# Hybrid recurrent and differential-attention block with top-4 mixture of experts

A Trainium2 kernel in raw Bass, and a series of changes to it. Each change is traced through the code, then its result is given.

The kernel normalises 256 tokens, runs a gated linear recurrence and an eight-head differential attention, merges the two branches, and then runs a routed expert layer and a final normalisation. Five engine programs run side by side and are ordered only by counting semaphores; PE writes eight PSUM banks, and ACT and DVE copy results out of them into SBUF tiles, many of which are slots of one `arena`. The attention part is a software pipeline of 12 steps in which PE computes the scores of one head, turns the weights of the head before it and multiplies the values of the one before that. The expert part is a runtime loop over 32 to 47 jobs of 64 token slots: PE gathers rows, makes the gate and up products in `bank[0]` and `bank[1]`, turns the activation through `bank[0]`, makes the down product in `bank[3]`, and scatters it into banks 4 to 7. Waits in that loop compare a semaphore with an expression in the job number `j`.

## The inputs

The reference program's inputs, by name, type and shape:

~~~text
x: float32 [1, 256, 1024]
norm_mix_g: float32 [1, 1024]
w_in: float32 [1, 1024, 7168]
conv_w: float32 [1, 4, 1024]
conv_b: float32 [1, 1024]
w_rg_a: float32 [1, 16, 64, 64]
b_rg_a: float32 [1, 16, 64]
w_rg_x: float32 [1, 16, 64, 64]
b_rg_x: float32 [1, 16, 64]
lru_lambda: float32 [1, 1024]
diff_lambda_q1: float32 [1, 64]
diff_lambda_k1: float32 [1, 64]
diff_lambda_q2: float32 [1, 64]
diff_lambda_k2: float32 [1, 64]
subln_g: float32 [1, 128]
rel_bias_table: float32 [32, 8]
w_proj_rnn: float32 [1, 1024, 1024]
w_proj_att: float32 [1, 1024, 1024]
w_out: float32 [1, 1024, 1024]
norm_ffn_g: float32 [1, 1024]
w_router: float32 [1, 1024, 32]
b_router: float32 [1, 32]
w_gate_e: float32 [1, 32, 1024, 1024]
b_gate_e: float32 [1, 32, 1024]
w_up_e: float32 [1, 32, 1024, 1024]
b_up_e: float32 [1, 32, 1024]
w_down_e: float32 [1, 32, 1024, 1024]
b_down_e: float32 [1, 32, 1024]
norm_final_g: float32 [1024]
~~~

## The kernel

This version passes the check below. Parts that the changes do not touch are left out, as marked.

~~~python
import math
from contextlib import ExitStack
import numpy as np
import concourse.bass as bass
from concourse import mybir
F32 = mybir.dt.float32
I32 = mybir.dt.int32
ALU = mybir.AluOpType
ACT = mybir.ActivationFunctionType
AX_X = mybir.AxisListType.X
P = 128
D = 1024
KC = D // P
T = 256
TT = T // P
H = 8
HD = 64
VD = 128
RB = 64
NBUCKET = 32
NE = 32
TOPK = 4
JB = 64
JOBS = 48
CH = 512
NQ = 4
DIFFS = 384
EPS = 1e-6
NEG = -1e30
LIMIT = 7.0
SWIGLU_ALPHA = 1.702
RGLRU_C = 8.0
LAM_INIT = 0.8 - 0.6 * math.exp(-0.3 * 0)
GELU_A = 0.044715
GELU_B = math.sqrt(2.0 / math.pi)
V_NORM, V_CONVW, V_CONVB, V_BA, V_BX, V_LAM, V_SUB = 0, 8, 40, 48, 56, 64, 72
NV = 73
MIX = ["xr", "v", "q", "k", "gr", "g0", "g1"]
COLUMN = {"xr": 0, "gr": D, "q": 2 * D, "k": 3 * D, "v": 4 * D, "g0": 5 * D, "g1": 6 * D}
STREAM = [(m, c) for m in MIX + ["prnn", "patt", "out"] for c in range(D // CH)]
UNITS = [(m, c, b) for m, c in STREAM for b in range(2)]
def unit(name, n=0):
    return [i for i, (m, _, _) in enumerate(UNITS) if m == name][n]
# ... lines 44 to 56 left out
SIGNALS = """x_loaded vectors_loaded block_diagonals_cleared block_diagonals_loaded onehot_loaded
rel_loaded lambda_vectors_loaded bias_vector_stored bias_tile_loaded router_loaded norm_rows_loaded
bias_rows_loaded x_again_loaded out_stored
identity_ready constants_ready query_zeros_ready bias_rows_cleared job_tiles_cleared
x_squared x_std x_normed vectors_turned vectors_ready norm_turned norm_ready bias_vector_done
bias_vector_ready lambda_sums_ready lambda_exps_ready lambda_ready softplus_in softplus_exp
softplus_ready conv_ready gates_done gates_out gates_ready decay_ready multiplier_in
multiplier_ready scan_ready gelu_square gelu_in gelu_tanh rnn_ready
scores_done scores_ready exps_done weights_ready weights_turned weights_out head_done head_out
heads_squared heads_summed heads_ms heads_std att_ready merged mixed
unit_done unit_out projection_out chunk_used
# ... lines 68 to 71 left out
JOB_SIGNALS = """selection gathered gather_out gather_turned input expert_onehot gate_done gate_clamped
sigmoid up_done up_clamped product activation weighted_selection scatter_turned scatter_ready
activation_turned activation_out down_done output_out scattered""".split()
def hybrid_block(nc, A, out):
    with ExitStack() as ctx:
        def sb(name, shape, dt=F32):
            return ctx.enter_context(nc.sbuf_tensor(name, shape, dt))
        def sem(name):
            return ctx.enter_context(nc.semaphore(name))
        WG = sb("w_gate_sb", [P, KC, D])
        WU = sb("w_up_sb", [P, KC, D])
        WD = sb("w_down_sb", [P, KC, D])
        wst = WD[:, :, :].rearrange("p a n -> p (a n)").rearrange("p (s k n) -> p s k n", s=2, k=KC)
        arena = sb("arena", [P, 12, 2048])
        def tile(n, a=KC, off=0, size=2048):
            return arena[:, n, off:off + size].rearrange("p (a b) -> p a b", a=a)
        hT = tile(0)
        hn = tile(1, TT)
        oT = tile(1)
        xrT = tile(2)
        xcT = tile(3)
# ... lines 93 to 97 left out
        blkd = tile(7, 16)
        qz = [tile(7), tile(8)]
        osq = tile(7)
        orr = tile(8)
        kT = tile(9)
        yaT = tile(9)
        vS = tile(10, TT)
        x2 = tile(10, TT)
        tb = tile(11)
# ... lines 107 to 123 left out
        def rt(off, *shape):
            ap = arena[:, 11, off:off + math.prod(shape)]
            return ap.rearrange("p (a b) -> p a b", a=shape[0]) if len(shape) == 2 else ap
# ... lines 127 to 152 left out
        wm = sb("wm", [P, 384])
        wT = sb("wT", [P, 384])
        st = sb("st", [P, 2, 12])
        jobi = sb("jobi", [1, 64], I32)
        bank = [ctx.enter_context(nc.psum_tensor(f"bank{i}", [P, 512], F32)) for i in range(8)]
        def halves(ps):
            return ps[:, :].rearrange("p (a b) -> p a b", a=2)
        def quarters(ps):
            return ps[:, :].rearrange("p (a b) -> p a b", a=4)
        head_size = P * (DIFFS + 1)
        scratch = nc.dram_tensor("bias_scratch", (H, head_size), F32, kind="Internal").ap()
# ... lines 164 to 169 left out
        W_EXP = {"gate": (A["w_gate_e"], WG), "up": (A["w_up_e"], WU), "down": (A["w_down_e"], WD)}
        def broadcast(a, shape):
            return bass.AP(a.tensor, a.offset, [[0, P], [1, shape]])
        block = ctx.enter_context(nc.Block())
        @block.sync
        def _(eng):
# ... lines 176 to 185 left out
            def chunk(i):
                m, c = STREAM[i]
                if m in COLUMN:
                    w, col = A["w_in"][0], COLUMN[m] + c * CH
                else:
                    w, col = A[{"prnn": "w_proj_rnn", "patt": "w_proj_att", "out": "w_out"}[m]][0], c * CH
                if i >= 2:
                    eng.wait_ge(s["chunk_used"], i - 1)
                eng.dma_start(wst[:, i % 2], w[:, col:col + CH].rearrange("(k p) n -> p k n", p=P)
                              ).then_inc(chunk_loaded[i % 2], 16)
# ... lines 196 to 218 left out
            def expert_load(m, q, expert):
                w, place = W_EXP[m]
                rows = D // NQ
                src = w[0][expert, q * rows:(q + 1) * rows, :].rearrange("a (k p) n -> p (a k) n", p=P)
                eng.dma_start(place[:, q * KC // NQ:(q + 1) * KC // NQ, :], src).then_inc(loaded[m][q], 16)
            first_late = STREAM.index(("gr", 0))
            for i in range(3, len(STREAM)):
# ... lines 226 to 229 left out
                if i == STREAM.index(("prnn", 1)):
                    eng.dma_start(g2row, broadcast(A["norm_ffn_g"], D)).then_inc(s["norm_rows_loaded"], 16)
                    eng.dma_start(gfrow, broadcast(A["norm_final_g"], D)).then_inc(s["norm_rows_loaded"], 16)
                    eng.wait_ge(s["head_done"], H)
                    for t in range(TT):
                        eng.dma_start(x2[:, t, :], A["x"][0, t * P:(t + 1) * P, :]).then_inc(s["x_again_loaded"], 16)
# ... lines 236 to 243 left out
            eng.wait_ge(s["job_table_ready"], 1)
            jobs = eng.value_load(jobi[0:1, JOBS:JOBS + 1], min_val=NE, max_val=JOBS - 1)
            with eng.Fori(1, jobs) as j:
                expert = eng.value_load(jobi[0:1, bass.ds(j, 1)], min_val=0, max_val=NE - 1)
                for m in ("gate", "up", "down"):
# ... lines 249 to 256 left out
        def _(eng):
            eng.memset(ident[:, :], 0.0).then_inc(s["identity_ready"], 1)
            eng.wait_ge(s["identity_ready"], 1)
            eng.affine_select(out=ident[:, :], in_=ident[:, :], compare_op=ALU.not_equal, fill=1.0, base=0,
                              pattern=[[-1, P]], channel_multiplier=1).then_inc(s["identity_ready"], 1)
            eng.wait_ge(s["identity_ready"], 2)
            eng.memset(rel[NBUCKET:NBUCKET + 1, :], NEG).then_inc(s["constants_ready"], 1)
            eng.wait_ge(s["constants_ready"], 1)
            eng.memset(blkd[:, :, :], 0.0).then_inc(s["block_diagonals_cleared"], 1)
            eng.wait_ge(s["block_diagonals_cleared"], 1)
            eng.memset(ones[:, :], 1.0).then_inc(s["constants_ready"], 1)
            eng.wait_ge(s["constants_ready"], 2)
            eng.iota(iota_slot[:, :].rearrange("p (a b) -> p a b", a=2), [[0, 2], [1, JB]], base=0,
                     channel_multiplier=0, allow_small_or_imprecise_dtypes=True).then_inc(s["constants_ready"], 1)
            eng.wait_ge(s["constants_ready"], 3)
            eng.iota(iota_job[:, :], [[1, JOBS]], base=0, channel_multiplier=0,
                     allow_small_or_imprecise_dtypes=True).then_inc(s["constants_ready"], 1)
            eng.wait_ge(s["constants_ready"], 4)
            eng.iota(ecol[:, :], [[1, 1]], base=0, channel_multiplier=1,
                     allow_small_or_imprecise_dtypes=True).then_inc(s["constants_ready"], 1)
            eng.wait_ge(s["constants_ready"], 5)
            eng.memset(tri[:, :], 1.0).then_inc(s["constants_ready"], 1)
            eng.wait_ge(s["constants_ready"], 6)
            eng.affine_select(out=tri[:, :], in_=tri[:, :], compare_op=ALU.is_ge, fill=0.0, base=0,
                              pattern=[[1, NE]], channel_multiplier=-1).then_inc(s["constants_ready"], 1)
            eng.wait_ge(s["constants_ready"], 7)
            eng.wait_ge(s["gates_done"], KC)
            eng.memset(qz[0][HD:P, :, :], 0.0).then_inc(s["query_zeros_ready"], 1)
            eng.wait_ge(s["query_zeros_ready"], 1)
            eng.memset(qz[1][0:HD, :, :], 0.0).then_inc(s["query_zeros_ready"], 1)
            eng.wait_ge(s["unit_done"], unit("prnn", 3) + 1)
            eng.memset(brow[:, :, :], 0.0).then_inc(s["bias_rows_cleared"], 1)
            eng.wait_ge(s["merged"], 4)
            eng.memset(swz[:, :, :, :], 0.0).then_inc(s["job_tiles_cleared"], 1)
            eng.wait_ge(s["job_tiles_cleared"], 1)
            eng.memset(ohj, 0.0).then_inc(s["job_tiles_cleared"], 1)
        @block.scalar
        def _(eng):
            eng.wait_ge(s["x_loaded"], 16 * TT)
            for t in range(TT):
                eng.activation(tile(2 + t)[:, 0:4, :].rearrange("p a b -> p (a b)"), hn[:, t, :], ACT.Square,
                               accum_out=small[:, t:t + 1]).then_inc(s["x_squared"], 1)
            eng.wait_ge(s["x_std"], 1)
            eng.activation(small[:, 4:6], small[:, 2:4], ACT.Sqrt).then_inc(s["x_std"], 1)
            eng.wait_ge(s["vectors_ready"], 1)
            for n in range(4):
                eng.wait_ge(s["norm_turned"], n + 1)
                for c in (2 * n, 2 * n + 1):
                    eng.activation(hT[:, c, :], bank[2 + n][:, (c % 2) * T:(c % 2 + 1) * T], ACT.Copy,
                                   scale=pvT[:, V_NORM + c:V_NORM + c + 1]).then_inc(s["norm_ready"], 1)
            eng.wait_ge(s["softplus_in"], 1)
# ... lines 308 to 310 left out
            def unit_out(u):
                m, c, b = UNITS[u]
                ps = bank[u % 2]
                f = 4 * c + 2 * b
                eng.wait_ge(s["unit_done"], u + 1)
                if m == "v":
                    ins = eng.activation(vS[:, b, c * CH:(c + 1) * CH], ps[:, :], ACT.Copy)
                elif m == "q":
                    eng.wait_ge(s["query_zeros_ready"], 2)
                    eng.activation(qz[0][0:HD, f:f + 2, :], halves(ps)[0:HD], ACT.Copy, scale=HD ** -0.5)
                    ins = eng.activation(qz[1][HD:P, f:f + 2, :], halves(ps)[HD:P], ACT.Copy, scale=HD ** -0.5)
                elif m in ("g0", "g1"):
                    ins = eng.activation((iT if m == "g0" else rT)[:, f:f + 2, :], halves(ps), ACT.Tanh, scale=0.5)
                else:
                    if m == "gr":
                        eng.wait_ge(s["scan_ready"], 1)
                    ins = eng.activation({"xr": xrT, "k": kT, "gr": xrT}[m][:, f:f + 2, :], halves(ps), ACT.Copy)
                ins.then_inc(s["unit_out"], 1)
            for u in range(unit("xr"), unit("v", 3) + 1):
# ... lines 330 to 356 left out
            def exps(h):
                b = h % 2
                eng.wait_ge(s["scores_ready"], h + 1)
                for n, (o, w) in enumerate(((0, 256), (256, 256), (512, 128), (640, 128))):
                    eng.activation(sc[:, b, o:o + w], sc[:, b, o:o + w], ACT.Exp, bias=st[:, b, n:n + 1],
                                   accum_out=st[:, b, 4 + n:5 + n]).then_inc(s["exps_done"], 1)
            def weights_out(h):
                if h >= 1:
                    eng.wait_ge(s["head_done"], h)
                eng.wait_ge(s["weights_turned"], h + 1)
                eng.activation(wT[:, :], bank[5][:, 0:384], ACT.Copy).then_inc(s["weights_out"], 1)
            def head_out(h):
                eng.wait_ge(s["head_done"], h + 1)
                eng.activation(oT[:, h, :], bank[6][:, 0:T], ACT.Copy
                               ).then_inc(s["head_out"], 1)
            for step in range(12):
                unit_out(unit("gr") + step)
                if step < H:
                    exps(step)
                if 1 <= step <= H:
                    weights_out(step - 1)
                if 2 <= step <= H + 1:
                    head_out(step - 2)
                if step == 4:
                    eng.wait_ge(s["unit_out"], unit("gr", 3) + 1)
                    eng.activation(xcT[:, :, :], xrT[:, :, :], ACT.Square).then_inc(s["gelu_square"], 1)
                if step == 7:
                    eng.wait_ge(s["gelu_in"], 1)
                    eng.activation(xcT[:, :, :], xcT[:, :, :], ACT.Tanh, scale=GELU_B).then_inc(s["gelu_tanh"], 1)
            eng.wait_ge(s["head_out"], H)
            eng.activation(osq[:, :, :], oT[:, :, :], ACT.Square).then_inc(s["heads_squared"], 1)
            eng.wait_ge(s["heads_ms"], 4)
            eng.activation(orr[:, :, :], orr[:, :, :], ACT.Sqrt).then_inc(s["heads_std"], 1)
            def squares(half, whole):
                eng.activation(junk, x2[:, 0, :], ACT.Square, accum_out=small[:, 0:1]).then_inc(half, 1)
                eng.wait_ge(half, 1)
                eng.activation(junk, x2[:, 1, :], ACT.Square, accum_out=small[:, 1:2]).then_inc(whole, 1)
            eng.wait_ge(s["mixed"], 4)
            squares(s["mixed_half_squared"], s["mixed_squared"])
            eng.wait_ge(s["mixed_ms"], 1)
            eng.activation(small[:, 4:6], small[:, 2:4], ACT.Sqrt).then_inc(s["mixed_std"], 1)
            for n in range(4):
                eng.wait_ge(s["ffn_turned"], n + 1)
                eng.activation(hfT[:, 2 * n:2 * n + 2, :], halves(bank[n]), ACT.Copy).then_inc(s["ffn_turned_out"], 1)
            eng.wait_ge(s["top_ready"], 1)
            for t in range(TT):
                eng.activation(r_exp[:, t, :], r_log[:, t, :], ACT.Exp, bias=r_nmx[:, t:t + 1]
                               ).then_inc(s["route_exps"], 1)
            eng.wait_ge(s["route_turned"], 1)
            eng.activation(r_tabT, bank[2][0:NE, :], ACT.Copy).then_inc(s["route_out"], 1)
            eng.wait_ge(job["gathered"], 1)
            eng.activation(xg, bank[2][:, :], ACT.Copy).then_inc(job["gather_out"], 1)
            eng.wait_ge(job["gather_turned"], 1)
            eng.activation(xgT, quarters(bank[2]), ACT.Copy).then_inc(job["input"], 1)
            eng.wait_ge(s["job_table_ready"], 1)
            jobs = eng.value_load(jobi[0:1, JOBS:JOBS + 1], min_val=NE, max_val=JOBS - 1)
            with eng.Fori(0, jobs) as j:
                eng.wait_ge(job["activation"], j)
                eng.wait_ge(job["gate_clamped"], j + 1)
                eng.activation(sg, gm, ACT.Sigmoid, scale=SWIGLU_ALPHA).then_inc(job["sigmoid"], 1)
                eng.wait_ge(job["gathered"], j + 2)
                eng.activation(xg, bank[2][:, :], ACT.Copy).then_inc(job["gather_out"], 1)
                eng.wait_ge(job["scattered"], j)
                eng.wait_ge(job["scatter_turned"], j + 1)
                turned = bank[3][:, 0:TT * P].rearrange("p (t n) -> p t n", t=TT)
                eng.activation(swz[0:JB, 0], turned[0:JB], ACT.Copy)
                eng.activation(swz[JB:P, 1], turned[JB:P], ACT.Copy).then_inc(job["scatter_ready"], 1)
                eng.wait_ge(job["up_done"], j + 1)
                eng.wait_ge(job["gather_turned"], j + 2)
                eng.activation(xgT, quarters(bank[2]), ACT.Copy).then_inc(job["input"], 1)
                eng.wait_ge(job["activation_turned"], j + 1)
                eng.activation(avT, quarters(bank[0]), ACT.Copy).then_inc(job["activation_out"], 1)
                eng.wait_ge(job["down_done"], j + 1)
                eng.activation(ys, bank[3][:, :], ACT.Copy).then_inc(job["output_out"], 1)
            eng.wait_ge(s["result_ready"], 4)
            squares(s["result_half_squared"], s["result_squared"])
            eng.wait_ge(s["result_ms"], 1)
            eng.activation(small[:, 4:6], small[:, 2:4], ACT.Sqrt).then_inc(s["result_std"], 1)
        @block.vector
        def _(eng):
            count = [0]
            def link(ins):
                count[0] += 1
                ins.then_inc(dve_order, 1)
                eng.wait_ge(dve_order, count[0])
# ... lines 442 to 483 left out
                    def tap(w):
                        return pvT[:, V_CONVW + w * KC + c:V_CONVW + w * KC + c + 1]
# ... lines 486 to 502 left out
                                     op0=ALU.mult, op1=ALU.mult).then_inc(s["multiplier_in"], 1)
            eng.wait_ge(s["multiplier_ready"], 1)
            link(eng.tensor_tensor(iT[:, :, :], iT[:, :, :], rT[:, :, :], ALU.mult))
            for c in range(KC):
                ins = eng.tensor_tensor_scan(yrT[:, c, :], xrT[:, c, :], iT[:, c, :], 0.0, ALU.mult, ALU.add)
            ins.then_inc(s["scan_ready"], 1)
            def scores_in(h):
                b = h % 2
                eng.wait_ge(s["scores_done"], h + 1)
                s1 = sc[:, b, 0:512].rearrange("p (n k) -> p n k", n=2)
                s0 = sc[:, b, 512:768].rearrange("p (n k) -> p n k", n=2)
                ps0 = bank[4][:, 0:T].rearrange("p (n k) -> p n k", n=2)
                if h == 0:
                    eng.wait_ge(s["bias_tile_loaded"], 16)
                link(eng.tensor_tensor(s1, halves(bank[2 + b]), tb[:, h:h + 1, :].to_broadcast([P, 2, T]), ALU.add))
                link(eng.tensor_tensor(s0, ps0, tb[:, h:h + 1, P:T].to_broadcast([P, 2, P]), ALU.add))
                eng.tensor_reduce(st[:, b, 8:10], s1, AX_X, ALU.max)
                link(eng.tensor_reduce(st[:, b, 10:12], s0, AX_X, ALU.max))
                eng.tensor_scalar(st[:, b, 0:4], st[:, b, 8:12], -1.0, None, ALU.mult
                                  ).then_inc(s["scores_ready"], 1)
            def weights_in(h):
                b = h % 2
                eng.wait_ge(s["exps_done"], 4 * (h + 1))
# ... lines 526 to 552 left out
            def gated(u):
                m, c, b = UNITS[u]
                f = 4 * c + 2 * b
                g = iT if m == "prnn" else rT
                eng.wait_ge(s["unit_done"], u + 1)
                ins = eng.scalar_tensor_tensor(out=g[:, f:f + 2, :], in0=g[:, f:f + 2, :], scalar=1.0,
                                               in1=halves(bank[u % 2]), op0=ALU.add, op1=ALU.mult)
                ins.then_inc(s["projection_out"], 1)
                if m == "patt":
                    eng.wait_ge(s["projection_out"], u + 1 - unit("prnn"))
                    eng.tensor_tensor(iT[:, f:f + 2, :], iT[:, f:f + 2, :], rT[:, f:f + 2, :], ALU.add
                                      ).then_inc(s["merged"], 1)
# ... lines 565 to 567 left out
            for n in range(4):
                eng.tensor_scalar(orr[:, 2 * n:2 * n + 2, :], halves(bank[2 + n]), 1.0 / VD, EPS, ALU.mult, ALU.add
                                  ).then_inc(s["heads_ms"], 1)
            gated(unit("prnn", 1))
            eng.wait_ge(s["heads_std"], 1)
            link(eng.reciprocal(orr[:, :, :], orr[:, :, :]))
            eng.scalar_tensor_tensor(out=yaT[:, :, :], in0=oT[:, :, :], scalar=lam[:, 6:7], in1=orr[:, :, :],
                                     op0=ALU.mult, op1=ALU.mult).then_inc(s["att_ready"], 1)
            for u in range(unit("prnn", 2), unit("patt", 3) + 1):
# ... lines 577 to 584 left out
            def inverse_rms(squared, ms, std):
                eng.wait_ge(squared, 1)
                eng.tensor_scalar(small[:, 2:4], small[:, 0:2], 1.0 / D, EPS, ALU.mult, ALU.add).then_inc(ms, 1)
                eng.wait_ge(std, 1)
                link(eng.reciprocal(small[:, 6:8], small[:, 4:6]))
# ... lines 590 to 638 left out
            link(eng.tensor_scalar(owork, more, ends, None, ALU.is_lt))
            eng.wait_ge(s["job_tiles_cleared"], 2)
            eng.tensor_copy(ohj[0:NE, 0:NE], ident[0:NE, 0:NE])
            eng.memset(block64[:, 0:NE], 0.0)
# ... lines 643 to 648 left out
            eng.tensor_copy(arena[:, 4, 1024:1024 + 2 * TT * JOBS], bank[0][:, 0:2 * TT * JOBS]
                            ).then_inc(s["job_columns_ready"], 1)
            eng.tensor_copy(jobi[0:1, 0:JOBS], bank[0][0:1, 256:256 + JOBS])
            eng.tensor_scalar(jobi[0:1, JOBS:JOBS + 1], bank[0][0:1, 256 + JOBS:257 + JOBS], float(NE), None,
                              ALU.add).then_inc(s["job_table_ready"], 1)
            def select(n):
                for t in range(TT):
                    ins = eng.tensor_scalar(sel[:, t, :], iota_slot[:, 0:JB], jcol[:, t, n], None, ALU.is_equal)
                ins.then_inc(job["selection"], 1)
            def expert_onehot(n):
                eng.tensor_scalar(ohb, ones[:, 0:JB], ohj[:, n], None, ALU.mult).then_inc(job["expert_onehot"], 1)
            eng.wait_ge(s["job_columns_ready"], 1)
            select(slice(0, 1))
            expert_onehot(slice(0, 1))
            eng.wait_ge(s["job_table_ready"], 1)
            jobs = eng.value_load(jobi[0:1, JOBS:JOBS + 1], min_val=NE, max_val=JOBS - 1)
            with eng.Fori(0, jobs) as j:
                eng.wait_ge(job["gathered"], j + 1)
                select(bass.ds(j + 1, 1))
                eng.wait_ge(job["scatter_turned"], j)
                for t in range(TT):
                    ins = eng.tensor_scalar(selw[:, t, :], iota_slot[:, :], jcol[:, t, bass.ds(j, 1)],
                                            gcol[:, t, bass.ds(j, 1)], ALU.is_equal, ALU.mult)
                ins.then_inc(job["weighted_selection"], 1)
                eng.wait_ge(job["gate_done"], j + 1)
                eng.tensor_scalar(gm, bank[0][:, :], LIMIT, None, ALU.min).then_inc(job["gate_clamped"], 1)
                eng.wait_ge(job["up_done"], j + 1)
                eng.tensor_scalar(uc, bank[1][:, :], LIMIT, -LIMIT, ALU.min, ALU.max).then_inc(job["up_clamped"], 1)
                eng.wait_ge(job["gate_clamped"], j + 1)
                eng.wait_ge(job["up_clamped"], j + 1)
                eng.scalar_tensor_tensor(out=uc, in0=uc, scalar=1.0, in1=gm, op0=ALU.add, op1=ALU.mult
                                         ).then_inc(job["product"], 1)
                eng.wait_ge(job["product"], j + 1)
                eng.wait_ge(job["sigmoid"], j + 1)
                eng.wait_ge(job["activation_turned"], j)
                eng.tensor_tensor(av, uc, sg, ALU.mult).then_inc(job["activation"], 1)
                expert_onehot(bass.ds(j + 1, 1))
            eng.wait_ge(job["scattered"], jobs)
            for t in range(TT):
                for h in range(2):
                    part = x2[:, t, h * CH:(h + 1) * CH]
                    eng.tensor_tensor(part, bank[4 + 2 * t + h][:, :], part, ALU.add).then_inc(s["result_ready"], 1)
            inverse_rms(s["result_squared"], s["result_ms"], s["result_std"])
            for t in range(TT):
                eng.scalar_tensor_tensor(out=h2[:, t, :], in0=x2[:, t, :], scalar=small[:, 6 + t:7 + t], in1=gfrow,
                                         op0=ALU.mult, op1=ALU.mult).then_inc(s["fin"], 1)
        @block.tensor
        def _(eng):
            eng.wait_ge(s["identity_ready"], 2)
            eng.wait_ge(s["vectors_loaded"], 16 * 7)
            eng.transpose(bank[7][:, 0:NV], pv[:, :], ident[0:NV, 0:NV]).then_inc(s["vectors_turned"], 1)
            eng.wait_ge(s["constants_ready"], 1)
            eng.wait_ge(s["rel_loaded"], 16)
            eng.wait_ge(s["onehot_loaded"], 16)
            eng.matmul(bank[6][0:H, 0:DIFFS], rel[:, :], onehot, start=True, stop=True
                       ).then_inc(s["bias_vector_done"], 1)
            def turn(src, banks, ready, turned):
                for n in range(4):
                    for c in (2 * n, 2 * n + 1):
                        for t in range(TT):
                            if n == 0 and c == 0:
                                eng.wait_ge(ready, t + 1)
                            ins = eng.transpose(bank[banks[n]][:, (c % 2) * T + t * P:(c % 2) * T + (t + 1) * P],
                                                src[:, t, c * P:(c + 1) * P], ident[:, :])
                    ins.then_inc(turned, 1)
            turn(hn, (2, 3, 4, 5), s["x_normed"], s["norm_turned"])
            eng.wait_ge(s["norm_ready"], KC)
            def product(u, rhs=None, lhsT=None):
                m, c, b = UNITS[u]
                i = u // 2
                if b == 0:
                    eng.wait_ge(chunk_loaded[i % 2], 16 * (i // 2 + 1))
                if u >= 2:
                    if u - 2 < unit("prnn"):
                        eng.wait_ge(s["unit_out"], u - 1)
                    elif u - 2 < unit("out"):
                        eng.wait_ge(s["projection_out"], u - 1 - unit("prnn"))
                    else:
                        eng.wait_ge(s["mixed"], u - 1 - unit("out"))
                w = wst[:, i % 2]
                ps = bank[u % 2]
                if rhs is not None:
                    for n in range(2):
                        for k in range(KC):
                            ins = eng.matmul(ps[:, n * T:(n + 1) * T], w[:, k, (2 * b + n) * P:(2 * b + n + 1) * P],
                                             rhs[:, k, :], start=(k == 0), stop=(k == KC - 1))
                else:
                    for k in range(KC):
                        ins = eng.matmul(ps[:, :], lhsT[:, k, b * P:(b + 1) * P], w[:, k, :],
                                         start=(k == 0), stop=(k == KC - 1))
                ins.then_inc(s["unit_done"], 1)
                if b == 1:
                    eng.wait_ge(s["unit_done"], u + 1)
                    eng.sem_inc(s["chunk_used"], 1)
            for n in range(4):
                product(unit("xr") + n, rhs=hT)
# ... lines 745 to 747 left out
            for n in range(KC):
# ... lines 749 to 751 left out
                for b in range(2):
                    g, c = n // 4, 2 * (n % 4) + b
                    ins = eng.matmul(bank[2 + n % 6][:, b * T:(b + 1) * T], blkd[:, g * KC + c, :], xcT[:, c, :],
                                     start=True, stop=True)
                ins.then_inc(s["gates_done"], 1)
            for n in range(4):
                product(unit("q") + n, rhs=hT)
            for n in range(4):
                product(unit("k") + n, rhs=hT)
            eng.wait_ge(s["gates_out"], KC)
            def scores(h):
                if h == 0:
                    eng.wait_ge(s["unit_out"], unit("k", 3) + 1)
                if h >= 1:
                    eng.wait_ge(s["scores_ready"], h)
                for n in range(2):
                    eng.matmul(bank[2 + h % 2][:, n * T:(n + 1) * T], qz[n][:, h, P:T], kT[:, h, :],
                               start=True, stop=True)
                for n in range(2):
                    ins = eng.matmul(bank[4][:, n * P:(n + 1) * P], qz[n][:, h, 0:P], kT[:, h, 0:P], start=True, stop=True)
                ins.then_inc(s["scores_done"], 1)
            def turn_weights(h):
                eng.wait_ge(s["weights_ready"], h + 1)
                if h >= 1:
                    eng.wait_ge(s["weights_out"], h)
                eng.transpose(bank[5][:, 0:P], wm[:, 256:384], ident[:, :])
                eng.transpose(bank[5][:, P:2 * P], wm[:, 0:P], ident[:, :])
                eng.transpose(bank[5][:, 2 * P:3 * P], wm[:, P:2 * P], ident[:, :]).then_inc(s["weights_turned"], 1)
            def head(h):
                eng.wait_ge(s["weights_out"], h + 1)
                if h >= 1:
                    eng.wait_ge(s["head_out"], h)
                v = [vS[:, t, h * VD:(h + 1) * VD] for t in range(TT)]
                eng.matmul(bank[6][:, 0:P], v[0], wT[:, 0:P], start=True, stop=True)
                eng.matmul(bank[6][:, P:T], v[0], wT[:, P:T], start=True, stop=False)
                eng.matmul(bank[6][:, P:T], v[1], wT[:, T:T + P], start=False, stop=True
                           ).then_inc(s["head_done"], 1)
            for step in range(12):
                product(unit("gr") + step, rhs=hT)
                if step < H:
                    scores(step)
                if 1 <= step <= H:
                    turn_weights(step - 1)
                if 2 <= step <= H + 1:
                    head(step - 2)
            eng.wait_ge(s["rnn_ready"], 1)
            product(unit("prnn"), rhs=yrT)
            eng.wait_ge(s["heads_squared"], 1)
            for n in range(4):
                eng.matmul(bank[2 + n][:, :], ones[:, 0:P], osq[:, 2 * n:2 * n + 2, :].rearrange("p a b -> p (a b)"),
                           start=True, stop=True).then_inc(s["heads_summed"], 1)
            for n in range(1, 4):
                product(unit("prnn", n), rhs=yrT)
# ... lines 805 to 827 left out
            eng.wait_ge(s["overflow_ready"], 1)
            eng.wait_ge(s["constants_ready"], 7)
            eng.matmul(bank[3][0:NE, 0:1], tri[:, :], novf, start=True, stop=True).then_inc(s["ends_done"], 1)
            eng.wait_ge(s["jobs_ready"], 1)
            for t in range(TT):
                o = t * JOBS
                eng.matmul(bank[0][:, o:o + JOBS], slotT[:, t * P:(t + 1) * P], ohj[0:NE, :], start=True, stop=False)
                eng.matmul(bank[0][:, o:o + JOBS], ones[0:NE, 0:P], block64, start=False, stop=True)
            for t in range(TT):
                o = (TT + t) * JOBS
                eng.matmul(bank[0][:, o:o + JOBS], gateT[:, t * P:(t + 1) * P], ohj[0:NE, :], start=True, stop=True)
            eng.matmul(bank[0][0:1, 256:256 + JOBS], ecol[:, :], ohj[0:NE, :], start=True, stop=True)
            eng.matmul(bank[0][0:1, 256 + JOBS:257 + JOBS], ones[0:NE, 0:1], novf, start=True, stop=True
                       ).then_inc(s["job_columns_done"], 1)
            eng.wait_ge(s["bias_rows_loaded"], 48)
            for t in range(TT):
                for h in range(2):
                    eng.matmul(bank[4 + 2 * t + h][:, :], gateT[:, t * P:(t + 1) * P], bdrow[:, h * CH:(h + 1) * CH],
                               start=True, stop=True, skip_group_check=True)
            def pair(ps, lhsT, w, **flags):
                for h in range(2):
                    ins = eng.matmul(ps[h * JB:(h + 1) * JB, :], lhsT, w[:, h * CH:(h + 1) * CH], **flags)
                return ins
            def block_of(turned, k):
                return turned[:, k % 4, (k // 4) * JB:(k // 4 + 1) * JB]
            def gather():
                for t in range(TT):
                    ins = pair(bank[2], sel[:, t, :], h2[:, t, :], start=(t == 0), stop=(t == TT - 1))
                ins.then_inc(job["gathered"], 1)
            def turn_gather():
                for c in range(4):
                    ins = eng.transpose(bank[2][:, c * P:(c + 1) * P], xg[:, c * P:(c + 1) * P], ident[:, :])
                ins.then_inc(job["gather_turned"], 1)
            eng.wait_ge(job["selection"], 1)
            gather()
            eng.wait_ge(job["gather_out"], 1)
            turn_gather()
            eng.wait_ge(s["job_table_ready"], 1)
            jobs = eng.value_load(jobi[0:1, JOBS:JOBS + 1], min_val=NE, max_val=JOBS - 1)
            with eng.Fori(0, jobs) as j:
                eng.wait_ge(job["input"], j + 1)
                eng.wait_ge(job["expert_onehot"], j + 1)
                eng.wait_ge(job["activation_out"], j)
                for m, ps, w, row, ready in (("gate", bank[0], WG, 0, "gate_done"), ("up", bank[1], WU, 1, "up_done")):
                    if m == "up":
                        eng.wait_ge(job["up_clamped"], j)
                    pair(ps, ohb, brow[:, row, :], start=True, stop=False)
                    for q in range(NQ):
                        eng.wait_ge(loaded[m][q], j * 16 + 16)
                        for k in (2 * q, 2 * q + 1):
                            ins = pair(ps, block_of(xgT, k), w[:, k, :], start=False, stop=(k == KC - 1))
                        if q < NQ - 1:
                            ins.then_inc(used[m], 1)
                        else:
                            ins.then_inc(job[ready], 1)
                            eng.wait_ge(job[ready], j + 1)
                            eng.sem_inc(used[m], 1)
                eng.wait_ge(job["selection"], j + 2)
                gather()
                eng.wait_ge(job["weighted_selection"], j + 1)
                eng.wait_ge(job["output_out"], j)
                for t in range(TT):
                    ins = eng.transpose(bank[3][:, t * P:(t + 1) * P], selw[:, t, :], ident[:, :])
                ins.then_inc(job["scatter_turned"], 1)
                eng.wait_ge(job["gather_out"], j + 2)
                turn_gather()
                eng.wait_ge(job["activation"], j + 1)
                for c in range(4):
                    ins = eng.transpose(bank[0][:, c * P:(c + 1) * P], av[:, c * P:(c + 1) * P], ident[:, :])
                ins.then_inc(job["activation_turned"], 1)
                eng.wait_ge(job["scatter_ready"], j + 1)
                eng.wait_ge(job["activation_out"], j + 1)
                for q in range(NQ):
                    eng.wait_ge(loaded["down"][q], j * 16 + 16)
                    for k in (2 * q, 2 * q + 1):
                        ins = pair(bank[3], block_of(avT, k), WD[:, k, :], start=(k == 0), stop=(k == KC - 1))
                    if q < NQ - 1:
                        ins.then_inc(used["down"], 1)
                    else:
                        ins.then_inc(job["down_done"], 1)
                        eng.wait_ge(job["down_done"], j + 1)
                        eng.sem_inc(used["down"], 1)
                eng.wait_ge(job["output_out"], j + 1)
                for t in range(TT):
                    for h in range(2):
                        ins = eng.matmul(bank[4 + 2 * t + h][:, :], swz[:, h, t, :], ys, start=False, stop=True,
                                         skip_group_check=True)
                ins.then_inc(job["scattered"], 1)
_INS = ["x", "norm_mix_g", "w_in", "conv_w", "conv_b", "w_rg_a", "b_rg_a", "w_rg_x", "b_rg_x", "lru_lambda",
        "diff_lambda_q1", "diff_lambda_k1", "diff_lambda_q2", "diff_lambda_k2", "subln_g", "rel_bias_table",
        "w_proj_rnn", "w_proj_att", "w_out", "norm_ffn_g", "w_router", "b_router", "w_gate_e", "b_gate_e",
        "w_up_e", "b_up_e", "w_down_e", "b_down_e", "norm_final_g"]
def kernel(**inputs):
    from concourse import bacc
    from concourse.bass_utils import run_bass_kernel_spmd
    nc = bacc.Bacc("TRN2", target_bir_lowering=False, num_devices=1)
    arrays, args = {}, {}
    for name in _INS:
        a = np.ascontiguousarray(inputs[name])
        arrays[f"in_{name}"] = a
        args[name] = nc.dram_tensor(f"in_{name}", a.shape, mybir.dt.from_np(a.dtype), kind="ExternalInput").ap()
    arrays["in_bucket_onehot"] = bucket_onehot()
    args["bucket_onehot"] = nc.dram_tensor("in_bucket_onehot", (NBUCKET + 1, DIFFS), F32, kind="ExternalInput").ap()
    result = nc.dram_tensor("out_0", (1, T, D), F32, kind="ExternalOutput").ap()
# ... lines 932 to 935 left out
~~~

## The check

Each version is built for the chip and then run in the instruction-level simulator with its race detector on. The run must end, and the outputs must be finite and agree with the reference within bounds. A version can fail by a data race (a PSUM bank conflict among them), a semaphore race, a deadlock, NaN or inf, wrong values, a read of memory that it has not written, or a refusal by the build. The simulator fills memory that was never written with NaN and refuses most reads of bytes that still belong to an earlier tile.

## Change 1, to the kernel above

~~~diff
--- before.py
+++ after.py
@@ -404,6 +404,8 @@
                                ).then_inc(s["route_exps"], 1)
             eng.wait_ge(s["route_turned"], 1)
             eng.activation(r_tabT, bank[2][0:NE, :], ACT.Copy).then_inc(s["route_out"], 1)
+            eng.sem_inc(job["activation_out"], 1)
+            eng.sem_inc(job["output_out"], 1)
             eng.wait_ge(job["gathered"], 1)
             eng.activation(xg, bank[2][:, :], ACT.Copy).then_inc(job["gather_out"], 1)
             eng.wait_ge(job["gather_turned"], 1)
@@ -411,20 +413,20 @@
             eng.wait_ge(s["job_table_ready"], 1)
             jobs = eng.value_load(jobi[0:1, JOBS:JOBS + 1], min_val=NE, max_val=JOBS - 1)
             with eng.Fori(0, jobs) as j:
-                eng.wait_ge(job["activation"], j)
+                eng.wait_ge(job["activation"], j + 1)
                 eng.wait_ge(job["gate_clamped"], j + 1)
                 eng.activation(sg, gm, ACT.Sigmoid, scale=SWIGLU_ALPHA).then_inc(job["sigmoid"], 1)
                 eng.wait_ge(job["gathered"], j + 2)
                 eng.activation(xg, bank[2][:, :], ACT.Copy).then_inc(job["gather_out"], 1)
-                eng.wait_ge(job["scattered"], j)
-                eng.wait_ge(job["scatter_turned"], j + 1)
+                eng.wait_ge(job["scattered"], j + 1)
+                eng.wait_ge(job["scatter_turned"], j + 2)
                 turned = bank[3][:, 0:TT * P].rearrange("p (t n) -> p t n", t=TT)
                 eng.activation(swz[0:JB, 0], turned[0:JB], ACT.Copy)
                 eng.activation(swz[JB:P, 1], turned[JB:P], ACT.Copy).then_inc(job["scatter_ready"], 1)
                 eng.wait_ge(job["up_done"], j + 1)
                 eng.wait_ge(job["gather_turned"], j + 2)
                 eng.activation(xgT, quarters(bank[2]), ACT.Copy).then_inc(job["input"], 1)
-                eng.wait_ge(job["activation_turned"], j + 1)
+                eng.wait_ge(job["activation_turned"], j + 2)
                 eng.activation(avT, quarters(bank[0]), ACT.Copy).then_inc(job["activation_out"], 1)
                 eng.wait_ge(job["down_done"], j + 1)
                 eng.activation(ys, bank[3][:, :], ACT.Copy).then_inc(job["output_out"], 1)
@@ -657,6 +659,8 @@
                 ins.then_inc(job["selection"], 1)
             def expert_onehot(n):
                 eng.tensor_scalar(ohb, ones[:, 0:JB], ohj[:, n], None, ALU.mult).then_inc(job["expert_onehot"], 1)
+            eng.sem_inc(job["activation"], 1)
+            eng.sem_inc(job["up_clamped"], 1)
             eng.wait_ge(s["job_columns_ready"], 1)
             select(slice(0, 1))
             expert_onehot(slice(0, 1))
@@ -665,7 +669,7 @@
             with eng.Fori(0, jobs) as j:
                 eng.wait_ge(job["gathered"], j + 1)
                 select(bass.ds(j + 1, 1))
-                eng.wait_ge(job["scatter_turned"], j)
+                eng.wait_ge(job["scatter_turned"], j + 1)
                 for t in range(TT):
                     ins = eng.tensor_scalar(selw[:, t, :], iota_slot[:, :], jcol[:, t, bass.ds(j, 1)],
                                             gcol[:, t, bass.ds(j, 1)], ALU.is_equal, ALU.mult)
@@ -675,15 +679,15 @@
                 eng.wait_ge(job["up_done"], j + 1)
                 eng.tensor_scalar(uc, bank[1][:, :], LIMIT, -LIMIT, ALU.min, ALU.max).then_inc(job["up_clamped"], 1)
                 eng.wait_ge(job["gate_clamped"], j + 1)
-                eng.wait_ge(job["up_clamped"], j + 1)
+                eng.wait_ge(job["up_clamped"], j + 2)
                 eng.scalar_tensor_tensor(out=uc, in0=uc, scalar=1.0, in1=gm, op0=ALU.add, op1=ALU.mult
                                          ).then_inc(job["product"], 1)
                 eng.wait_ge(job["product"], j + 1)
                 eng.wait_ge(job["sigmoid"], j + 1)
-                eng.wait_ge(job["activation_turned"], j)
+                eng.wait_ge(job["activation_turned"], j + 1)
                 eng.tensor_tensor(av, uc, sg, ALU.mult).then_inc(job["activation"], 1)
                 expert_onehot(bass.ds(j + 1, 1))
-            eng.wait_ge(job["scattered"], jobs)
+            eng.wait_ge(job["scattered"], jobs + 1)
             for t in range(TT):
                 for h in range(2):
                     part = x2[:, t, h * CH:(h + 1) * CH]
@@ -858,6 +862,9 @@
                 for c in range(4):
                     ins = eng.transpose(bank[2][:, c * P:(c + 1) * P], xg[:, c * P:(c + 1) * P], ident[:, :])
                 ins.then_inc(job["gather_turned"], 1)
+            eng.sem_inc(job["scattered"], 1)
+            eng.sem_inc(job["scatter_turned"], 1)
+            eng.sem_inc(job["activation_turned"], 1)
             eng.wait_ge(job["selection"], 1)
             gather()
             eng.wait_ge(job["gather_out"], 1)
@@ -885,18 +892,18 @@
                 eng.wait_ge(job["selection"], j + 2)
                 gather()
                 eng.wait_ge(job["weighted_selection"], j + 1)
-                eng.wait_ge(job["output_out"], j)
+                eng.wait_ge(job["output_out"], j + 1)
                 for t in range(TT):
                     ins = eng.transpose(bank[3][:, t * P:(t + 1) * P], selw[:, t, :], ident[:, :])
                 ins.then_inc(job["scatter_turned"], 1)
                 eng.wait_ge(job["gather_out"], j + 2)
                 turn_gather()
-                eng.wait_ge(job["activation"], j + 1)
+                eng.wait_ge(job["activation"], j + 2)
                 for c in range(4):
                     ins = eng.transpose(bank[0][:, c * P:(c + 1) * P], av[:, c * P:(c + 1) * P], ident[:, :])
                 ins.then_inc(job["activation_turned"], 1)
                 eng.wait_ge(job["scatter_ready"], j + 1)
-                eng.wait_ge(job["activation_out"], j + 1)
+                eng.wait_ge(job["activation_out"], j + 2)
                 for q in range(NQ):
                     eng.wait_ge(loaded["down"][q], j * 16 + 16)
                     for k in (2 * q, 2 * q + 1):
@@ -907,7 +914,7 @@
                         ins.then_inc(job["down_done"], 1)
                         eng.wait_ge(job["down_done"], j + 1)
                         eng.sem_inc(used["down"], 1)
-                eng.wait_ge(job["output_out"], j + 1)
+                eng.wait_ge(job["output_out"], j + 2)
                 for t in range(TT):
                     for h in range(2):
                         ins = eng.matmul(bank[4 + 2 * t + h][:, :], swz[:, h, t, :], ys, start=False, stop=True,
~~~

The change raises `activation_out`, `output_out`, `activation`, `up_clamped`, `scattered`, `scatter_turned` and `activation_turned` once before the job loop, and raises by one most thresholds that wait on them. Two things are to be checked: whether PE's unshifted waits on `activation_out` and `up_clamped` still leave `bank[0]` and `bank[1]` free to overwrite, and whether each shifted wait matches one extra increment.

In iteration j PE holds the down product on `eng.wait_ge(job["activation_out"], j + 2)`. One increment was made before the loop, so this needs j + 1 copies into `avT`. At the top of iteration j ≥ 1 PE has therefore already waited for j copies out of `bank[0]`, and the weaker `eng.wait_ge(job["activation_out"], j)` decides nothing. In iteration j - 1 PE also waited for `activation` at j + 1, which counts j writes of `av`. Each such write follows the wait for `product`, whose instruction waited for `up_clamped`, so the clamp reading `bank[1]` is complete. Both banks are free; at j = 0 the two thresholds are 0 as they were.

Seven semaphores gain one increment each, and twelve waits rise by one. ACT has four: `activation`, `scattered`, `scatter_turned`, `activation_turned`. DVE has four: `scatter_turned`, `up_clamped`, `activation_turned`, `scattered`. PE has four: `output_out` twice, `activation`, `activation_out`. Each still demands the same number of loop increments. The early increments stand ahead of the job loops, so no job holds them back.

Verdict: it passes the check.

Result: the version passed the check.

## Change 2, to the kernel above

~~~diff
--- before.py
+++ after.py
@@ -279,16 +279,13 @@
             eng.wait_ge(s["constants_ready"], 6)
             eng.affine_select(out=tri[:, :], in_=tri[:, :], compare_op=ALU.is_ge, fill=0.0, base=0,
                               pattern=[[1, NE]], channel_multiplier=-1).then_inc(s["constants_ready"], 1)
-            eng.wait_ge(s["constants_ready"], 7)
             eng.wait_ge(s["gates_done"], KC)
             eng.memset(qz[0][HD:P, :, :], 0.0).then_inc(s["query_zeros_ready"], 1)
-            eng.wait_ge(s["query_zeros_ready"], 1)
             eng.memset(qz[1][0:HD, :, :], 0.0).then_inc(s["query_zeros_ready"], 1)
             eng.wait_ge(s["unit_done"], unit("prnn", 3) + 1)
             eng.memset(brow[:, :, :], 0.0).then_inc(s["bias_rows_cleared"], 1)
             eng.wait_ge(s["merged"], 4)
             eng.memset(swz[:, :, :, :], 0.0).then_inc(s["job_tiles_cleared"], 1)
-            eng.wait_ge(s["job_tiles_cleared"], 1)
             eng.memset(ohj, 0.0).then_inc(s["job_tiles_cleared"], 1)
         @block.scalar
         def _(eng):
~~~

The change removes three GpSimd waits: on `constants_ready` after `tri`, on `query_zeros_ready` between the `qz` memsets, and on `job_tiles_cleared` between the `swz` and `ohj` memsets. Two things are to be checked: whether the instructions that may now overlap touch disjoint bytes, and whether every consumer of `tri`, `qz`, `swz` and `ohj` is ordered behind the full count of its semaphore.

`qz[0]` is `tile(7)` and its memset covers partitions 64 to 127; `qz[1]` is `tile(8)` and its memset covers partitions 0 to 63. They share no byte, and the retained wait for `gates_done` stands in front of both. `tri` is finished before every later memset in the kernel as it stood, and none of those memsets, `brow`, `swz` and `ohj` included, waits for PE's read of `tri`. A memset over `tri` would have wiped it before that read or raced with it, and the kernel passed, so `tri` cannot lie under bytes that they zero. `swz` and `ohj` are both live in the job loop with different contents, PE reading `swz[:, h, t, :]` and DVE reading `ohj[:, n]`, so they are disjoint too.

`constants_ready` gets seven increments, and PE waits for 7 before its matmul on `tri`. ACT waits for `query_zeros_ready` at 2, the count of both memsets, before it fills `qz`; PE's scores then wait for ACT's later `unit_out` of the `k` units. DVE waits for `job_tiles_cleared` at 2 before writing `ohj` and raises `job_table_ready` after that. ACT enters the loop where it writes `swz` only behind `job_table_ready`. Each full count needs every memset, in whatever order they complete.

Verdict: it passes the check.

Result: the version passed the check.

## Change 3, on top of change 1

~~~diff
--- before.py
+++ after.py
@@ -426,7 +426,7 @@
                 eng.wait_ge(job["up_done"], j + 1)
                 eng.wait_ge(job["gather_turned"], j + 2)
                 eng.activation(xgT, quarters(bank[2]), ACT.Copy).then_inc(job["input"], 1)
-                eng.wait_ge(job["activation_turned"], j + 2)
+                eng.wait_ge(job["activation_turned"], j + 1)
                 eng.activation(avT, quarters(bank[0]), ACT.Copy).then_inc(job["activation_out"], 1)
                 eng.wait_ge(job["down_done"], j + 1)
                 eng.activation(ys, bank[3][:, :], ACT.Copy).then_inc(job["output_out"], 1)
@@ -874,10 +874,10 @@
             with eng.Fori(0, jobs) as j:
                 eng.wait_ge(job["input"], j + 1)
                 eng.wait_ge(job["expert_onehot"], j + 1)
-                eng.wait_ge(job["activation_out"], j)
+                eng.wait_ge(job["activation_out"], j + 1)
                 for m, ps, w, row, ready in (("gate", bank[0], WG, 0, "gate_done"), ("up", bank[1], WU, 1, "up_done")):
                     if m == "up":
-                        eng.wait_ge(job["up_clamped"], j)
+                        eng.wait_ge(job["up_clamped"], j + 1)
                     pair(ps, ohb, brow[:, row, :], start=True, stop=False)
                     for q in range(NQ):
                         eng.wait_ge(loaded[m][q], j * 16 + 16)
~~~

The change raises by one PE's loop-top thresholds on `activation_out` and `up_clamped`, and lowers by one the scalar engine's threshold on `activation_turned` before it fills `avT`. Two things are to be checked: whether both loop-top waits can be met in every iteration, the first included, and whether the copy into `avT` follows the current job's transposes of `av` into `bank[0]`.

ACT and DVE each raise one of these semaphores before the loop, so `activation_out` and `up_clamped` reach 1 without any job, and at j = 0 both loop-top waits ask for 1. For j ≥ 1 they ask for j copies into `avT` and j clamps into `uc`. In iteration j - 1 PE already waited for `activation_out` at j + 1, and for `activation` at j + 1, which DVE raises behind that job's clamp. Both waits can be met every time.

PE also raises `activation_turned` once before the loop. ACT's wait is now `eng.wait_ge(job["activation_turned"], j + 1)`, and the count is 1 + j before job j has turned anything, so it passes without the current transposes. The wait in front of it, `eng.wait_ge(job["gather_turned"], j + 2)`, reaches no further in PE's stream than `turn_gather()`, which PE issues ahead of the four transposes of `av`.

At j = 0, then, ACT may read all 512 columns of `bank[0]` on 128 partitions while PE still writes them. The Trainium skill's page "PSUM — Partial Sum Buffer" calls this a bank collision with corrupted reads.

Verdict: it fails with a data race.

Result: the version failed with a data race.

~~~text
PsumBankConflict: PSUM bank conflict (core 0): Activation READ(bank0) and the earlier PE WRITE(bank0) both use PSUM bank 0, partitions 0-31, and nothing orders them: the earlier instruction is PE instruction #795 and engine Activation is only synchronized with PE instructions through #791. Two engines may not access one 2048-byte PSUM bank within the same 32-partition quadrant at the same time, reads included and whether or not their bytes overlap (here partitions 0-127 on PE and 0-127 on Activation): the bank is one single-ported RAM per partition and the hardware does not arbitrate. On trn2 the NEFF runs to completion and NRT reports TRAINIUM_NC_ERROR_TYPE_PSUM_COLLISION (NRT_EXEC_COMPLETED_WITH_ERR, code 1004), a colliding read can return corrupted data and a colliding Activation or DVE write is mostly dropped; measured for every pairing of a PE write, an Activation read or write and a DVE read or write in one block, clean across quadrants and across banks. Order the two with a semaphore wait, or put them on different banks. (neuron-cc's scheduler fences such pairs, in a pass concourse does not run; Tile serializes the accesses to each PSUM bank.)
[cut]
~~~

## Change 4, on top of change 1

~~~diff
--- before.py
+++ after.py
@@ -679,7 +679,7 @@
                 eng.wait_ge(job["up_done"], j + 1)
                 eng.tensor_scalar(uc, bank[1][:, :], LIMIT, -LIMIT, ALU.min, ALU.max).then_inc(job["up_clamped"], 1)
                 eng.wait_ge(job["gate_clamped"], j + 1)
-                eng.wait_ge(job["up_clamped"], j + 2)
+                eng.wait_ge(job["up_clamped"], j + 1)
                 eng.scalar_tensor_tensor(out=uc, in0=uc, scalar=1.0, in1=gm, op0=ALU.add, op1=ALU.mult
                                          ).then_inc(job["product"], 1)
                 eng.wait_ge(job["product"], j + 1)
@@ -874,10 +874,10 @@
             with eng.Fori(0, jobs) as j:
                 eng.wait_ge(job["input"], j + 1)
                 eng.wait_ge(job["expert_onehot"], j + 1)
-                eng.wait_ge(job["activation_out"], j)
+                eng.wait_ge(job["activation_out"], j + 1)
                 for m, ps, w, row, ready in (("gate", bank[0], WG, 0, "gate_done"), ("up", bank[1], WU, 1, "up_done")):
                     if m == "up":
-                        eng.wait_ge(job["up_clamped"], j)
+                        eng.wait_ge(job["up_clamped"], j + 1)
                     pair(ps, ohb, brow[:, row, :], start=True, stop=False)
                     for q in range(NQ):
                         eng.wait_ge(loaded[m][q], j * 16 + 16)
~~~

The change raises by one PE's loop-top thresholds on `activation_out` and `up_clamped`, and lowers by one the vector engine's threshold on `up_clamped` before `scalar_tensor_tensor`. Two things are to be checked: whether `scalar_tensor_tensor` reads `uc` only after the current job's clamp has completed, and whether PE's loop-top waits can be met in every iteration, the first included.

DVE raises `up_clamped` once before the loop, so it stands at 1 + j before job j's clamp. DVE then issues the clamp `eng.tensor_scalar(uc, bank[1][:, :], LIMIT, -LIMIT, ALU.min, ALU.max)`, waits for `gate_clamped` at j + 1, which the earlier write of `gm` raises, and waits for `up_clamped` at j + 1. At j = 0 that asks for 1, which the early increment supplies. `scalar_tensor_tensor` with `in0=uc` can therefore start with the write of `gm` known complete and the write of `uc` not.

Both instructions are on DVE, but the Trainium skill's page "VectorE: DVE Perf Modes" says that its drain does not make a same-engine read after write safe, and that the tail of the written tile was read stale. The read of `uc` races with the clamp in every iteration, beginning with the first.

PE's loop-top waits are sound. At j = 0 both ask for 1 and have it; for j ≥ 1 PE already waited in iteration j - 1 for `activation_out` at j + 1, and for the `av` write behind that job's clamp.

Verdict: it fails with a data race.

Result: the version failed with a data race.

~~~text
RaceCondition: Single-core race (core 0)
READ(arena) without proper synchronization with prior op WRITE(arena) which is DVE instruction #240, but this READ is only synchronized with DVE instructions through #239.
Prior Instruction I-1049 : DVE TensorScalarPtr wait:S[job_up_done]>=R[DVE_tmp_1002] out=[dt.float32@arena_set+5632:[[24576, 128], [1, 512]]] in=[dt.float32@bank1_set:[[512, 128], [1, 512]], 7, -7] op0=AluOpType.min reverse0=False op1=AluOpType.max reverse1=False apply_transpose=False is_tensor_scalar_addr=False is_scalar_tensor_tensor=False is_tensor_tensor_scan=False negate_second_output=False  update:S[job_up_clamped]++1
[cut]
~~~

## Change 5, on top of change 1

~~~diff
--- before.py
+++ after.py
@@ -874,10 +874,10 @@
             with eng.Fori(0, jobs) as j:
                 eng.wait_ge(job["input"], j + 1)
                 eng.wait_ge(job["expert_onehot"], j + 1)
-                eng.wait_ge(job["activation_out"], j)
+                eng.wait_ge(job["activation_out"], j + 1)
                 for m, ps, w, row, ready in (("gate", bank[0], WG, 0, "gate_done"), ("up", bank[1], WU, 1, "up_done")):
                     if m == "up":
-                        eng.wait_ge(job["up_clamped"], j)
+                        eng.wait_ge(job["up_clamped"], j + 1)
                     pair(ps, ohb, brow[:, row, :], start=True, stop=False)
                     for q in range(NQ):
                         eng.wait_ge(loaded[m][q], j * 16 + 16)
~~~

The change raises by one the thresholds of the waits on `activation_out` and `up_clamped` that PE makes before the gate and up products. Two things are to be checked: whether the increments made before the loop let both waits pass in the first iteration, and whether in later iterations the increments they need never depend on work PE issues behind them.

ACT issues `eng.sem_inc(job["activation_out"], 1)` ahead of its wait for `gathered` at 1, and DVE issues `eng.sem_inc(job["up_clamped"], 1)` ahead of its first `select`. PE enters iteration 0 by waiting for `input` at 1, from ACT's later copy into `xgT`, and for `expert_onehot` at 1, from DVE's later `expert_onehot(slice(0, 1))`. The two raised waits then ask for 1 each. The early increments supply it, and neither increment stands behind a job.

For j ≥ 1, `activation_out` at j + 1 is the early increment plus j copies into `avT`. In iteration j - 1 PE made the wait `eng.wait_ge(job["activation_out"], j + 2)` with the same value, j + 1, before that job's down product. `up_clamped` at j + 1 is the early increment plus j clamps. In iteration j - 1 PE also waited for `activation` at j + 1, counting j writes of `av`; DVE issues the last of them behind its own wait for `up_clamped` at j + 1. Both counts are thus reached before PE comes to iteration j, and neither depends on a product issued behind the wait.

Verdict: it passes the check.

Result: the version passed the check.
